# A change to a kernel

A Trainium2 kernel in raw Bass. Each change is traced through the code before it is run; then its result is given, and at the end why.

## The inputs

From the reference program:

~~~python
D_MODEL = 1024
BATCH = 1
SEQ = 128
DEPTH = 1
DEC_BATCH = 1
DEC_SEQ = 128
PAST_LEN = 128
GRID_W = 64
N_HEADS_ATT = 8
N_KV_HEADS = 2
GQA_GROUP = N_HEADS_ATT // N_KV_HEADS
DH_ATT = 64
D_ATT = N_HEADS_ATT * DH_ATT
ROPE_THETA = 10000.0
Q_BLOCK = 128
N_HEADS_M = 4
DH_M = 128
D_M = N_HEADS_M * DH_M
CHUNK = 128
D_MIX = D_ATT + D_M
N_GATE_COLS = 4 * N_HEADS_M
P_IN = D_ATT + 2 * N_KV_HEADS * DH_ATT + 4 * D_M + N_GATE_COLS
N_EXPERTS = 64
TOP_K = 8
N_GROUPS = 8
TOPK_GROUPS = 4
D_EXPERT = 256
ROUTED_SCALE = 2.5
TOKEN_BLOCK = 128
EPS = 1e-6
NEG_INIT = -1e30
kernel_name = "hybrid_mlstm_gqa_moe_diffusion_step"
_drawn_inputs = setup_inputs
def setup_inputs(seed: int = 0) -> dict:
    key = jax.random.key(seed)
    ks = jax.random.split(key, 32)
    nrm = lambda i, shape, s=1.0: jax.random.normal(ks[i], shape, jnp.float32) * s
    d = D_MODEL
    return {
        "x_prompt": nrm(0, (BATCH, SEQ, d)),
        "x_sample": nrm(1, (DEC_BATCH, DEC_SEQ, d)),
        "cache_attn_k": nrm(2, (DEC_BATCH, DEPTH, N_KV_HEADS, PAST_LEN, DH_ATT)),
        "cache_attn_v": nrm(3, (DEC_BATCH, DEPTH, N_KV_HEADS, PAST_LEN, DH_ATT)),
        "state_mlstm_c": nrm(4, (DEC_BATCH, DEPTH, 2, N_HEADS_M, DH_M, DH_M), 0.1),
        "state_mlstm_n": nrm(5, (DEC_BATCH, DEPTH, 2, N_HEADS_M, DH_M), 0.1),
        "state_mlstm_m": nrm(6, (DEC_BATCH, DEPTH, 2, N_HEADS_M), 0.5),
        "c": nrm(7, (DEC_BATCH, d)),
        "c_ctx": nrm(8, (d,)),
        "w_mod": nrm(9, (DEPTH, d, 6 * d), 0.3 * d ** -0.5),
        "b_mod": nrm(10, (DEPTH, 6 * d), 0.02),
        "norm1_w": 1.0 + nrm(11, (DEPTH, d), 0.05),
        "norm2_w": 1.0 + nrm(12, (DEPTH, d), 0.05),
        "w_in": nrm(13, (DEPTH, d, P_IN), d ** -0.5),
        "q_norm_w": 1.0 + nrm(14, (DEPTH, DH_ATT), 0.05),
        "k_norm_w": 1.0 + nrm(15, (DEPTH, DH_ATT), 0.05),
        "b_gates": nrm(16, (DEPTH, 2, 2, N_HEADS_M), 0.1) + jnp.array([0.0, 3.0], jnp.float32)[None, :, None, None],
        "m_norm_w": 1.0 + nrm(17, (DEPTH, D_M), 0.05),
        "w_out": nrm(18, (DEPTH, D_MIX, d), D_MIX ** -0.5),
        "router_w": nrm(19, (DEPTH, d, N_EXPERTS), d ** -0.5),
        "router_bias": nrm(20, (DEPTH, N_EXPERTS), 0.01),
        "w_gate": nrm(21, (DEPTH, N_EXPERTS, d, D_EXPERT), d ** -0.5),
        "w_up": nrm(22, (DEPTH, N_EXPERTS, d, D_EXPERT), d ** -0.5),
        "w_down": nrm(23, (DEPTH, N_EXPERTS, D_EXPERT, d), D_EXPERT ** -0.5),
        "ws_gate": nrm(24, (DEPTH, d, D_EXPERT), d ** -0.5),
        "ws_up": nrm(25, (DEPTH, d, D_EXPERT), d ** -0.5),
        "ws_down": nrm(26, (DEPTH, D_EXPERT, d), D_EXPERT ** -0.5),
    }
def setup_inputs(seed=0):
    import zlib
    import numpy as np
    out = dict(_drawn_inputs(seed))
    spreads = {}
    factors = {'cache_attn_k': 4.052,
     'cache_attn_v': 4.055,
     'state_mlstm_c': 5.06,
     'state_mlstm_n': 8.0,
     'state_mlstm_m': 7.33,
     'q_norm_w': 8.0,
     'm_norm_w': 8.0,
     'router_bias': 2.764}
    for name, (base, spread) in spreads.items():
        noise = np.random.default_rng([zlib.crc32(name.encode()), seed]).standard_normal(out[name].shape)
        drawn = base * np.exp(spread * noise) if base else spread * noise
        out[name] = __import__('jax').numpy.asarray(drawn.astype(out[name].dtype))
    for name, factor in factors.items():
        out[name] = (out[name] * factor).astype(out[name].dtype)
    return out
~~~

## The kernel

This version passes the check below. Parts that the changes do not touch are left out, as marked.

~~~python
from contextlib import ExitStack
import numpy as np
import concourse.bass as bass
from concourse import mybir
F32 = mybir.dt.float32
F32R = mybir.dt.float32r
I32 = mybir.dt.int32
ALU = mybir.AluOpType
ACT = mybir.ActivationFunctionType
AX = mybir.AxisListType
P = 128
NST = 2
D = 1024
KD = D // P
NH, NKV, DH = 8, 2, 64
GQ = NH // NKV
NM, DM = 4, 128
NE, TOPK, NG, TOPG = 64, 8, 8, 4
GE = NE // NG
FE = 256
JF = FE // P
# ... lines 22 to 24 left out
ROUTED_SCALE = 2.5
# ... lines 26 to 28 left out
CHUNKS = [(0, 512), (512, 272), (784, 512), (1296, 512), (1808, 512), (2320, 512)]
HEADS = [[0, 2, 4, 6, 1, 3, 5, 7], [0, 2, 1, 3, 4, 6, 5, 7]]
ROWS = 40
CAP = 64
ROUNDS = NST * P // CAP
EW = KD * FE
SLOT = 3 * EW
# ... lines 36 to 41 stand in the diff
    with ctx:
        early = ExitStack()
        late = ExitStack()
        def sb(name, shape, dt=F32, where=ctx):
            return where.enter_context(nc.sbuf_tensor(name, shape, dt))
        def sem(name):
            return ctx.enter_context(nc.semaphore(name))
        def bc(ap, axis, shape):
            return ap.unsqueeze(axis).to_broadcast(shape)
        bank = [ctx.enter_context(nc.psum_tensor(f"bank{b}", [P, 512], F32)) for b in range(8)]
        filled = [sem(f"bank{b}_filled") for b in range(8)]
# ... lines 53 to 59 stand in the diff
                     "pj5_0:4 pj5_1:5 bm0_0:6 bm0_1:7 pv0:0 pt1_0:1 pt1_1:2 pt1_2:3 pt1_3:4 rg2_0:5 rg2_1:6 "
# ... lines 61 to 67 stand in the diff
        for name, b, reads in plan:
            before[name] = n_drain[b]
# ... lines 70 to 72 left out
        def claim(name):
            if before[name]:
                nc.tensor.wait_ge(drained[where[name]], before[name])
            return bank[where[name]]
        def complete(name, ins):
            ins.then_inc(filled[where[name]], 1)
        def product(eng, name):
            eng.wait_ge(filled[where[name]], fills[name])
            return bank[where[name]]
        def drain(name, ins):
            ins.then_inc(drained[where[name]], 1)
        def evacuated(eng, name):
            eng.wait_ge(drained[where[name]], drains[name])
        ring = sb("ring", [P, NSLOT * SLOT])
        xt = sb("xt", [P, NST, D])
# ... lines 88 to 95 left out
        ccol = sb("ccol", [P, NST, KD])
# ... lines 97 to 101 left out
        modc = sb("modc", [P, 2, KD, NST])
# ... lines 103 to 128 left out
        m0 = sb("m0", [ROWS, 1], where=early)
# ... lines 130 to 148 left out
        ws = sb("ws", [P, SLOT], where=late)
        before_tok = sb("before_tok", [P, P], where=late)
        iota = sb("iota", [P, CAP], where=late)
        hhi = sb("hhi", [P, NST, KD, P], F32R, where=late)
        hlo = sb("hlo", [P, NST, KD, P], F32R, where=late)
        pone = sb("pone", [P, NST, 2, CAP], F32R, where=late)
# ... lines 155 to 160 left out
        yhi = sb("yhi", [P, 2, 512], F32R, where=late)
        ylo = sb("ylo", [P, 2, 512], F32R, where=late)
        sc = sb("sc", [P, NST, NE], where=late)
# ... lines 164 to 169 left out
        gmask = sb("gmask", [P, NST, 2, NG], where=late)
        bm = sb("bm", [P, NST, NE], where=late)
        brep = sb("brep", [P, NST, NE], where=late)
# ... lines 173 to 180 stand in the diff
        sact = xn[:, 512:1024].rearrange("p (j n) -> p j n", j=JF)
        outb = xn[:, :].rearrange("p (s d) -> p s d", s=NST)
        late.close()
        x_loaded, c_loaded, col_loaded = sem("x_loaded"), sem("c_loaded"), sem("col_loaded")
        chunk_loaded = [sem(f"chunk_loaded{i}") for i in range(4)]
        chunk_used = sem("chunk_used")
        wout_loaded = sem("wout_loaded")
        qk_loaded, grow_loaded, ml_loaded, cm_loaded = sem("qk_loaded"), sem("grow_loaded"), sem("ml_loaded"), sem("cm_loaded")
        ws_loaded, rt_loaded = sem("ws_loaded"), sem("rt_loaded")
        consts, const_masks, pick_ready = sem("consts"), sem("const_masks"), sem("pick_ready")
        late_consts = sem("late_consts")
        c_exp, c_silu = sem("c_exp"), sem("c_silu")
        sq_ready, ms_ready, sd_ready, xn_ready = sem("sq_ready"), sem("ms_ready"), sem("sd_ready"), sem("xn_ready")
        ab_ready, ab2_ready = sem("ab_ready"), sem("ab2_ready")
        qk_ms, qk_sd = sem("qk_ms"), sem("qk_sd")
        qk_ready = sem("qk_ready")
        kout_ready = sem("kout_ready")
        gates_in, lf_abs, lf_exp, lf_ln, rows_in, rows_exp, m0_set = (
            sem("gates_in"), sem("lf_abs"), sem("lf_exp"), sem("lf_ln"), sem("rows_in"), sem("rows_exp"), sem("m0_set"))
        mx_ready, p_exp, p_ready = sem("mx_ready"), sem("p_exp"), sem("p_ready")
        dlog_ready, dexp_ready, d_ready = sem("dlog_ready"), sem("dexp_ready"), sem("d_ready")
        kw_ready = sem("kw_ready")
        mw_loaded, state_out = sem("mw_loaded"), sem("state_out")
        h_ms, h_sd, o_sig, hm_ready = sem("h_ms"), sem("h_sd"), sem("o_sig"), sem("hm_ready")
        x1_ready = sem("x1_ready")
        score_ready, chosen_ready, posm_ready, cnt_ready = (
            sem("score_ready"), sem("chosen_ready"), sem("posm_ready"), sem("cnt_ready"))
        hhi_ready, ssil_ready, sact_ready, acc_ready = sem("hhi_ready"), sem("ssil_ready"), sem("sact_ready"), sem("acc_ready")
        dve_done, act_done, pool_done = sem("dve_done"), sem("act_done"), sem("pool_done")
        out_done = sem("out_done")
        gu_loaded = [sem(f"gu_loaded{s}") for s in range(NSLOT)]
        dn_loaded = [sem(f"dn_loaded{s}") for s in range(NSLOT)]
        one_ready, one_used = sem("one_ready"), sem("one_used")
        x_filled = [sem(f"xe_filled{i}") for i in range(2)]
        x_copied = [sem(f"xe_copied{i}") for i in range(2)]
        t_filled, t_copied = sem("t_filled"), sem("t_copied")
# ... lines 217 to 222 stand in the diff
            seen[key] += 1
            ins.then_inc(s, 1)
# ... lines 225 to 232 left out
        mod_first = {}
        proj_chunk = {}
        last_use = []
        used = 0
        for what in ("A0", "A1", 0, 1, 2, 3, "g1", 4, "m0", "m1", 5, "g2"):
# ... lines 238 to 242 left out
            else:
                lo, w = CHUNKS[what]
# ... lines 245 to 267 left out
        def _(sp):
            def chunk_free(i):
                if isinstance(last_use[i], str):
                    product(sp, last_use[i])
                else:
                    sp.wait_ge(chunk_used, last_use[i])
            def load_chunk(i):
                if i >= 4:
                    chunk_free(i - 4)
                for src, off, w in loads[i]:
# ... lines 278 to 285 stand in the diff
                sp.dma_start(ring[:, s * SLOT:s * SLOT + EW], gate_dram[e]).then_inc(gu_loaded[s], 16)
                sp.dma_start(ring[:, s * SLOT + EW:s * SLOT + 2 * EW], up_dram[e]).then_inc(gu_loaded[s], 16)
            def load_down(s, e):
                sp.dma_start(ring[:, s * SLOT + 2 * EW:(s + 1) * SLOT], down_dram[e]).then_inc(dn_loaded[s], 16)
# ... lines 290 to 294 left out
            product(sp, "y1_1")
            sp.wait_ge(state_out, 16 * 6)
# ... lines 297 to 307 stand in the diff
                    for s in (2 * pr, 2 * pr + 1):
                        load_gate_up(s, e0 + s)
                    sp.wait_ge(y_filled, done * 2 + (2 * pr + 2))
# ... lines 311 to 314 left out
            sp.wait_ge(cnt_ready, 1)
            cnt = sp.value_load(cint[0:1, 0:1], min_val=0, max_val=NST * P)
            for r in range(1, ROUNDS):
# ... lines 318 to 327 stand in the diff
                then_wait(pool, "pool", pool_done, ins)
            chain(pool.memset(ident[:, :], 0.0))
            pool.affine_select(out=ident[:, :], in_=ident[:, :], compare_op=ALU.not_equal, fill=1.0, base=0,
                               pattern=[[-1, P]], channel_multiplier=1).then_inc(consts, 1)
            pool.memset(ones[:, :], 1.0).then_inc(consts, 1)
# ... lines 333 to 388 left out
            pool.affine_select(out=before_tok[:, :], in_=before_tok[:, :], compare_op=ALU.is_gt, fill=0.0, base=0,
                               pattern=[[1, P]], channel_multiplier=-1).then_inc(late_consts, 1)
            pool.iota(iota[:, :], [[1, CAP]], base=0, channel_multiplier=0,
                      allow_small_or_imprecise_dtypes=True).then_inc(late_consts, 1)
# ... lines 393 to 400 stand in the diff
            def chunk_ready(i):
# ... lines 402 to 417 left out
            def mod_columns(name, buf):
                evacuated(pe, f"r{name}_0")
                evacuated(pe, f"r{name}_1")
                prod = f"c{name}" if name[0] == "A" else f"cM{name[1]}"
                ps = claim(prod)
                for k in range(KD):
                    ins = mm(ps[:, NST * k:NST * k + NST], rsb[0:BROW, buf, k::KD], pick[0:BROW, :, 0],
                             start=True, stop=True)
                complete(prod, ins)
# ... lines 427 to 435 left out
            def transpose_tokens(prefix, ready, count):
                pe.wait_ge(ready, count)
                for b in range(4):
                    ps = claim(f"{prefix}{b}")
                    for k in range(4):
                        ins = nc.tensor.transpose(ps[:, k * P:k * P + P], xnv[:, b % 2, 4 * (b // 2) + k, :], ident[:, :])
                    complete(f"{prefix}{b}", ins)
            def project(c):
                lo, w = CHUNKS[c]
                chunk_ready(proj_chunk[c])
                wv = chunk(proj_chunk[c])[:, 0:KD * w].rearrange("p (k n) -> p k n", k=KD)
# ... lines 447 to 452 stand in the diff
                pe.wait_ge(qk_ready, s + 1)
# ... lines 454 to 554 left out
            def m_out_transposes(s):
                pe.wait_ge(hm_ready, s + 1)
                ps = claim(f"hm{s}")
# ... lines 558 to 573 stand in the diff
            pe.wait_ge(gates_in, 1)
            ps = claim("gatesT")
# ... lines 576 to 621 left out
            for s in range(NST):
# ... lines 623 to 625 left out
                for n in range(2):
                    ps = claim(f"y{s}_{n}")
                    for k in range(KD):
                        ins = mm(ps[:, :], hT[:, k, s * P:s * P + P], wout[:, k, 512 * n:512 * n + 512],
                                 start=(k == 0), stop=(k == KD - 1))
# ... lines 631 to 642 stand in the diff
            for s in range(NST):
                for a in range(2):
                    ps = claim(f"hb{s}_{a}")
# ... lines 646 to 659 stand in the diff
            mm(ps[:, NE:2 * NE], ones[:, :], chosen[:, 0, :], start=True, stop=False)
            mm(ps[:, NE:2 * NE], before_tok[:, :], chosen[:, 1, :], start=False, stop=True)
            mm(ps[:, 2 * NE:3 * NE], ones[:, :], chosen[:, 0, :], start=True, stop=False)
# ... lines 663 to 677 stand in the diff
                    pe.wait_ge(posm_ready, 1)
                ps = bank[7] if half == 0 else bank[4]
                for k in range(4):
                    kk = 4 * half + k
                    for i, (s, h) in enumerate(((0, hhi), (0, hlo), (1, hhi), (1, hlo))):
                        ins = mm(ps[:, k * P:k * P + P], h[:, s, kk, :], pone[:, s, :, :].rearrange("p a b -> p (a b)"), start=(i == 0), stop=(i == 3))
                ins.then_inc(x_filled[half], 1)
            def slots_to_tokens(e, pair_no):
                pe.wait_ge(one_ready, pair_no + 1)
                for s in range(NST):
                    nc.tensor.transpose(bank[5][:, s * P:s * P + P], pone_f(s), ident[:, :])
                for s in range(NST):
                    ins = mm(bank[5][:, 256:258], pone_f(s), gate[:, s, bass.ds(e, 2)], start=(s == 0), stop=(s == 1))
# ... lines 691 to 701 stand in the diff
                        w = ring[:, base:base + 2 * EW].rearrange("p (g k f) -> p g k f", g=2, k=KD)[:, :, k, :]
# ... lines 703 to 764 stand in the diff
            pe.wait_ge(cnt_ready, 1)
# ... lines 766 to 769 left out
            pe.sem_inc(all_done, 1)
# ... lines 771 to 780 stand in the diff
            act.wait_ge(c_loaded, 32)
# ... lines 782 to 788 stand in the diff
                A(rstd[:, i, :], ss[:, i, :], ACT.Sqrt).then_inc(sd_ready, 1)
            def layer_input(prefix, a, b):
                for n in (1, 3):
# ... lines 792 to 796 left out
                    drain(f"{prefix}{n}", ins)
            def copy_out(name, dst, cols_=slice(0, 512), src_shape=None, **kw_):
# ... lines 799 to 802 left out
                drain(name, A(dst, src, ACT.Copy, **kw_))
# ... lines 804 to 812 stand in the diff
            def proj_out(c):
                lo, w = CHUNKS[c]
                copy_out(f"pj{c}_1", proj[:, 1, lo:lo + w], slice(0, w))
            def softmax_exp(s):
                nk = (s + 1) * P
                per = 512 // nk
                for h in range(NH):
# ... lines 820 to 827 left out
                    if h % per == per - 1:
                        drain(name, ins)
# ... lines 830 to 909 left out
            A(sc[:, :, :].rearrange("p s e -> p (s e)"), ps[:, 0:2 * NE], ACT.Sigmoid).then_inc(score_ready, 1)
            act.wait_ge(score_ready, 1)
            act.sem_inc(drained[where["rt"]], 1)
            for s in range(NST):
                for a in range(2):
                    ps = product(act, f"hb{s}_{a}")
                    drain(f"hb{s}_{a}", A(hhi[:, s, 4 * a:4 * a + 4, :], ps[:, :].rearrange("p (a b) -> p a b", a=4), ACT.Copy))
            ps = product(act, "sg")
            drain("sg", A(ssil[:, :, :], ps[:, :].rearrange("p (a b) -> p a b", a=JF), ACT.Silu))
            def gathered(half, n):
# ... lines 920 to 941 stand in the diff
            cnt = act.value_load(cint[0:1, 0:1], min_val=0, max_val=NST * P)
# ... lines 943 to 946 left out
        def _(dve):
            V = nc.vector
            def chain(ins):
                then_wait(dve, "dve", dve_done, ins)
# ... lines 951 to 956 left out
            def token_norm(i):
                dve.wait_ge(sq_ready, 2 * (i + 1))
                V.tensor_scalar(ss[:, i, :], ss[:, i, :], 1.0 / D, EPS, ALU.mult, ALU.add).then_inc(ms_ready, 1)
                dve.wait_ge(sd_ready, i + 1)
                chain(V.reciprocal(rstd[:, i, :], rstd[:, i, :]))
                for s in range(NST):
                    V.tensor_scalar(xnv[:, s, :, :], xt[:, s, :].rearrange("t (p k) -> t k p", k=KD),
                                    rstd[:, i, s:s + 1], None, ALU.mult).then_inc(xn_ready, 1)
            def rows_out(name, buf):
                ps = product(dve, f"r{name}_0")
                drain(f"r{name}_0", V.tensor_copy(rsb[0:BROW, buf, 0:512], ps[0:BROW, :]))
            def mod_vector(name, q, j, mc):
                ps = product(dve, name)
                drain(name, V.tensor_tensor(mc[:, q, :, :], ps[:, 0:KD * NST].rearrange("p (k s) -> p k s", k=KD),
                                            bc(bcol[:, j, :], 2, [P, KD, NST]), ALU.add))
            def mod_scale(name, i, mc, ac, ready):
                evacuated(dve, name)
                V.scalar_tensor_tensor(out=ac[:, :, :], in0=mc[:, 1, :, :], scalar=1.0,
                                       in1=bc(ncol[:, i, :], 2, [P, KD, NST]), op0=ALU.add, op1=ALU.mult).then_inc(ready, 1)
                dve.wait_ge(ready, 1)
            def layer_input(prefix, a, b):
                for n in (0, 2):
                    ps = product(dve, f"{prefix}{n}")
                    for i in range(4):
                        k = 4 * (n // 2) + i
# ... lines 982 to 992 stand in the diff
            layer_input("xT", acol, modc)
            def proj_out(c):
                lo, w = CHUNKS[c]
                ps = product(dve, f"pj{c}_0")
                drain(f"pj{c}_0", V.tensor_copy(proj[:, 0, lo:lo + w], ps[:, 0:w]))
            def qk_norm(s):
# ... lines 999 to 1004 left out
                V.tensor_scalar(ssq[:, :], ssq[:, :], 1.0 / DH, EPS, ALU.mult, ALU.add).then_inc(qk_ms, 1)
# ... lines 1006 to 1063 left out
            def softmax_norm(s):
# ... lines 1065 to 1067 left out
                pv = pw[:, 0:NH * nk].rearrange("p (h k) -> p h k", k=nk)
# ... lines 1069 to 1222 left out
            drain("nT", V.tensor_copy(nst[:, :], ps[0:NH, 0:P]))
            dve.wait_ge(o_sig, 2)
            heads_out(1)
            for s in range(NST):
                for n in range(2):
# ... lines 1228 to 1231 left out
                    drain(f"y{s}_{n}", ins)
                    evacuated(dve, f"y{s}_{n}")
                    V.tensor_tensor(xt[:, s, w], xt[:, s, w], gb[:, s, w], ALU.add).then_inc(x1_ready, 1)
# ... lines 1235 to 1241 stand in the diff
                    ins = V.max(b8[:, s, g, :], bi[:, s, g * GE:(g + 1) * GE])
            chain(ins)
            chain(V.tensor_tensor(gs[:, :, :], b8[:, :, :, 0], b8[:, :, :, 1], ALU.add))
            for s in range(NST):
# ... lines 1246 to 1256 left out
                chain(V.tensor_tensor(grp(bm), grp(bm), bc(gmask[:, s, 1, :], 2, [P, NG, GE]), ALU.add))
                chain(V.max(b8b[:, s, :], bm[:, s, :]))
# ... lines 1259 to 1271 stand in the diff
                    dve.wait_ge(drained[where[f"hb{s}_{a}"]], drains[f"hb{s}_{a}"] - 1)
                    v = slice(4 * a, 4 * a + 4)
                    ins = V.tensor_tensor(hlo[:, s, v, :], ps[:, :].rearrange("p (a b) -> p a b", a=4),
                                          hhi[:, s, v, :].bitcast(F32), ALU.subtract)
# ... lines 1276 to 1335 stand in the diff
                with dve.If(cnt > r * overflow_at):
                    all_pairs(r)
# ... lines 1338 to 1345 stand in the diff
_OUTS = [("y_prompt", (1, P, D)), ("y_sample", (1, P, D)), ("new_attn_k", (1, 1, NKV, P, DH)),
# ... lines 1347 to 1353 left out
    for axis, where in enumerate((tok // GRID_W, tok % GRID_W)):
# ... lines 1355 to 1374 left out
~~~

## The check

Each version is built for the chip and then run in the instruction-level simulator with its race detector on. The run must end, and the outputs must be finite and agree with the reference within bounds. A version can fail by a data race, a semaphore race, a deadlock, NaN or inf, wrong values, a read of memory that it has not written, or a refusal by the build. The simulator fills memory that was never written with NaN and refuses most reads of bytes that still belong to an earlier tile.

## Change 1, to the kernel above

~~~diff
--- before.py
+++ after.py
@@ -36,6 +36,7 @@
 NSLOT = 4
 CT = 4
 BROW = P // CT * (CT - 1) + NST
+SPANS = [(1, 4), (4, 8), (8, NE // 4 - 1)]
 CH = 4096
 def build(nc, t, o, overflow_at=CAP):
     ctx = ExitStack()
@@ -53,7 +54,7 @@
         drained = [sem(f"bank{b}_drained") for b in range(8)]
         def banks(text):
             return [(name, int(b), 1) for name, b in (item.split(":") for item in text.split())]
-        plan = banks("xT0:0 xT1:1 xT2:2 xT3:3 rA0_0:4 rA0_1:5 rA1_0:6 rA1_1:7 cA0:4 cA1:5 "
+        plan = banks("rA0_0:4 rA0_1:5 cA0:6 xT0:0 xT1:1 xT2:2 xT3:3 rA1_0:7 rA1_1:4 cA1:5 "
                      "pj0_0:0 pj0_1:1 pj1_0:2 pj1_1:3 pj2_0:0 pj2_1:1 gatesT:5 pj3_0:2 pj3_1:3 aq0:6 ak0:7 "
                      "rg1_0:4 rg1_1:5 cols:6 s0_0:7 s0_1:4 pj4_0:0 pj4_1:1 aq1:5 ak1:6 qm0:2 km0:3 rm0_0:7 rm0_1:4 "
                      "s1_0:0 s1_1:1 s1_2:2 s1_3:3 cM0:5 rm1_0:6 rm1_1:7 pt0_0:4 pt0_1:5 st0:6 cM1:7 "
@@ -61,7 +62,7 @@
                      "qm1:7 km1:0 pv1:1 nd0_0:2 nd0_1:3 den0:4 st1:5 bm1_0:6 bm1_1:7 c0:0 c1:1 in_0:2 in_1:3 "
                      "gg1_0:4 gg1_1:5 gg1_2:6 gg1_3:7 nT:0 nd1_0:1 nd1_1:2 den1:3 hm0:4 y0_0:5 y0_1:6 hm1:7 "
                      "y1_0:0 y1_1:4 gg2_0:1 gg2_1:2 gg2_2:3 gg2_3:7 x2T0:5 x2T1:6 x2T2:0 x2T3:4 rt:5")
-        plan += [("hb0_0", 6, 2), ("hb0_1", 4, 2), ("hb1_0", 0, 2), ("hb1_1", 1, 2), ("sg", 2, 1), ("su", 3, 1),
+        plan += [("hb0_0", 6, 2), ("hb0_1", 4, 2), ("hb1_0", 0, 2), ("hb1_1", 1, 2), ("sg", 2, 1),
                  ("pos", 7, 1)]
         where, fills, drains, before = {}, {}, {}, {}
         n_fill, n_drain = [0] * 8, [0] * 8
@@ -173,8 +174,8 @@
         b8b = sb("b8b", [P, NST, 8], where=late)
         chosen = sb("chosen", [P, NST, NE], where=late)
         gsum = sb("gsum", [P, NST, 2], where=late)
-        gate = sb("gate", [P, NST, NE + 2], where=late)
-        posm = sb("posm", [P, NE + 2, NST], where=late)
+        gate = sb("gate", [P, NST, NE], where=late)
+        posm = sb("posm", [P, NE, NST], where=late)
         cmax = sb("cmax", [P, 1], where=late)
         cint = sb("cint", [P, 1], I32, where=late)
         ssil = xn[:, 0:512].rearrange("p (j n) -> p j n", j=JF)
@@ -217,6 +218,7 @@
         e_filled, e_silu, e_act = sem("e_filled"), sem("e_silu"), sem("e_act")
         a_filled, a_copied = sem("a_filled"), sem("a_copied")
         y_filled, y_hi, y_lo = sem("y_filled"), sem("y_hi"), sem("y_lo")
+        gate_ready, su_filled = sem("gate_ready"), sem("su_filled")
         c_used, all_done, final_ready = sem("c_used"), sem("all_done"), sem("final_ready")
         seen = {"dve": 0, "act": 0, "pool": 0}
         def then_wait(eng, key, s, ins):
@@ -278,8 +280,13 @@
                     kk, n = src.shape[1], src.shape[2]
                     dst = chunk(i)[:, 0:kk * w].rearrange("p (k n) -> p k n", k=kk)[:, :, off:off + n]
                     sp.dma_start(dst, src).then_inc(chunk_loaded[i % 4], 16)
+            sp.dma_start(ccol[:, 0, :], t["c_ctx"].rearrange("(p k) -> p k", k=KD)).then_inc(c_loaded, 16)
+            sp.dma_start(ccol[:, 1, :], t["c"][0].rearrange("(p k) -> p k", k=KD)).then_inc(c_loaded, 16)
             for i in range(N_LOADS):
-                if i == proj_chunk[5]:
+                if i == mod_first["A1"]:
+                    sp.dma_start(xt[:, 0, :], t["x_prompt"][0]).then_inc(x_loaded, 16)
+                    sp.dma_start(xt[:, 1, :], t["x_sample"][0]).then_inc(x_loaded, 16)
+                if i == mod_first["m0"]:
                     sp.dma_start(wout, t["w_out"][0].rearrange("(k p) n -> p k n", p=P)).then_inc(wout_loaded, 16)
                 load_chunk(i)
             def load_gate_up(s, e):
@@ -297,11 +304,11 @@
             sp.wait_ge(drained[where["y1_1"]], drains["y1_1"])
             sp.wait_ge(x1_ready, 4)
             sp.dma_start(ws[:, 0:EW], t["ws_gate"][0].rearrange("(p k) f -> p (k f)", k=KD)).then_inc(ws_loaded, 16)
-            sp.dma_start(ws[:, EW:2 * EW], t["ws_up"][0].rearrange("(p k) f -> p (k f)", k=KD)).then_inc(ws_loaded, 16)
-            sp.dma_start(ws[:, 2 * EW:3 * EW], t["ws_down"][0].rearrange("(p j) n -> p (j n)", j=JF)).then_inc(ws_loaded, 16)
             for s in range(2, NSLOT):
                 load_gate_up(s, s)
                 load_down(s, s)
+            sp.dma_start(ws[:, EW:2 * EW], t["ws_up"][0].rearrange("(p k) f -> p (k f)", k=KD)).then_inc(ws_loaded, 16)
+            sp.dma_start(ws[:, 2 * EW:3 * EW], t["ws_down"][0].rearrange("(p j) n -> p (j n)", j=JF)).then_inc(ws_loaded, 16)
             def refill(e0, done):
                 for pr in range(NSLOT // 2):
                     sp.wait_ge(e_filled, done + (pr + 1))
@@ -318,10 +325,11 @@
                 with sp.If(cnt > r * overflow_at):
                     with sp.Fori(0, NE // NSLOT) as g:
                         refill(g * NSLOT, g * (NSLOT // 2) + (r * NE - NSLOT) // 2)
-            sp.wait_ge(final_ready, 4)
-            sp.dma_start(o["y_prompt"][0], outb[:, 0, :]).then_inc(out_done, 16)
-            sp.dma_start(o["y_sample"][0], outb[:, 1, :]).then_inc(out_done, 16)
-            sp.wait_ge(out_done, 32)
+            for i, (n, s) in enumerate(((1, 0), (1, 1), (0, 0), (0, 1))):
+                w = slice(512 * n, 512 * n + 512)
+                sp.wait_ge(final_ready, i + 1)
+                sp.dma_start(o["y_sample" if s else "y_prompt"][0][:, w], outb[:, s, w]).then_inc(out_done, 16)
+            sp.wait_ge(out_done, 64)
         @block.gpsimd
         def _(pool):
             def chain(ins):
@@ -393,8 +401,6 @@
             chain(pool.memset(tri[:, :, :], 1.0))
             pool.affine_select(out=tri[:, :, :], in_=tri[:, :, :], compare_op=ALU.is_gt, fill=0.0, base=0,
                                pattern=[[1, NG], [-1, NG]], channel_multiplier=0).then_inc(late_consts, 1)
-            pool.memset(posm[:, :, :], -1.0).then_inc(late_consts, 1)
-            pool.memset(gate[:, :, :], 0.0).then_inc(late_consts, 1)
         @block.tensor
         def _(pe):
             mm = nc.tensor.matmul
@@ -447,6 +453,8 @@
                 for s in range(NST):
                     ps = claim(f"pj{c}_{s}")
                     for k in range(KD):
+                        if c == 0 and k % 4 == 0:
+                            evacuated(pe, f"xT{s + k // 2}")
                         ins = mm(ps[:, 0:w], hT[:, k, s * P:s * P + P], wv[:, k, :], start=(k == 0), stop=(k == KD - 1))
                     complete(f"pj{c}_{s}", ins)
             def qk_transposes(s):
@@ -558,16 +566,14 @@
                 for h in range(NM):
                     ins = nc.tensor.transpose(ps[:, h * P:h * P + P], hs[:, s, h * DM:h * DM + DM], ident[:, :])
                 complete(f"hm{s}", ins)
-            pe.wait_ge(consts, 2)
-            transpose_tokens("xT", xn_ready, 2)
             pe.wait_ge(c_silu, 1)
             pe.wait_ge(pick_ready, 2)
             mod_rows("A0")
+            mod_columns("A0", 0)
+            pe.wait_ge(consts, 2)
+            transpose_tokens("xT", xn_ready, 2)
             mod_rows("A1")
-            mod_columns("A0", 0)
             mod_columns("A1", 1)
-            for b in range(4):
-                evacuated(pe, f"xT{b}")
             project(0)
             project(1)
             project(2)
@@ -631,12 +637,12 @@
                     complete(f"y{s}_{n}", ins)
             mod_spread("g2", 1)
             transpose_tokens("x2T", xn_ready, 4)
-            for b in range(4):
-                evacuated(pe, f"x2T{b}")
             pe.wait_ge(rt_loaded, 32)
             ps = claim("rt")
             for s in range(NST):
                 for k in range(KD):
+                    if k % 4 == 0:
+                        evacuated(pe, f"x2T{s + k // 2}")
                     ins = mm(ps[:, s * NE:(s + 1) * NE], hT[:, k, s * P:s * P + P], rw[:, k, :],
                              start=(k == 0), stop=(k == KD - 1))
             complete("rt", ins)
@@ -646,14 +652,14 @@
                     for k in range(4):
                         ins = nc.tensor.transpose(ps[:, k * P:k * P + P], hT[:, 4 * a + k, s * P:s * P + P], ident[:, :])
                     complete(f"hb{s}_{a}", ins)
-            pe.wait_ge(ws_loaded, 48)
-            for name, off in (("sg", 0), ("su", EW)):
-                ps = claim(name)
+            def shared_product(ps, off):
                 w = ws[:, off:off + EW].rearrange("p (k f) -> p k f", k=KD)
                 for j in range(JF):
                     for k in range(KD):
                         ins = mm(ps[:, j * 256:(j + 1) * 256], w[:, k, j::JF], hT[:, k, :], start=(k == 0), stop=(k == KD - 1))
-                complete(name, ins)
+                return ins
+            pe.wait_ge(ws_loaded, 16)
+            complete("sg", shared_product(claim("sg"), 0))
             pe.wait_ge(chosen_ready, 1)
             ps = claim("pos")
             mm(ps[:, 0:NE], before_tok[:, :], chosen[:, 0, :], start=True, stop=True)
@@ -663,15 +669,20 @@
             ins = mm(ps[:, 2 * NE:3 * NE], ones[:, :], chosen[:, 1, :], start=False, stop=True)
             complete("pos", ins)
             acc = [[bank[0], bank[1]], [bank[2], bank[3]]]
-            pe.wait_ge(sact_ready, 1)
-            for name in ("hb1_0", "hb1_1", "sg", "su"):
+            for name in ("hb1_0", "hb1_1", "sg"):
                 evacuated(pe, name)
-            wd = ws[:, 2 * EW:].rearrange("p (j n) -> p j n", j=JF)
-            for s in range(NST):
-                for n in range(2):
-                    for j in range(JF):
-                        mm(acc[s][n][:, :], sact[:, j, s * P:s * P + P], wd[:, j, 512 * n:512 * n + 512],
-                           start=(j == 0), stop=False, skip_group_check=True)
+            def shared_up(gathers):
+                pe.wait_ge(x_copied[0], gathers)
+                pe.wait_ge(ws_loaded, 48)
+                shared_product(bank[7], EW).then_inc(su_filled, 1)
+                pe.wait_ge(sact_ready, 1)
+            def shared_down():
+                wd = ws[:, 2 * EW:].rearrange("p (j n) -> p j n", j=JF)
+                for s in range(NST):
+                    for n in range(2):
+                        for j in range(JF):
+                            mm(acc[s][n][:, :], sact[:, j, s * P:s * P + P], wd[:, j, 512 * n:512 * n + 512],
+                               start=False, stop=False, skip_group_check=True)
             def gather(half, pair_no):
                 if half == 0:
                     pe.wait_ge(one_ready, pair_no + 1)
@@ -691,11 +702,11 @@
                 ins.then_inc(t_filled, 1)
             def pone_f(s):
                 return pone[:, s, :, :].rearrange("p a b -> p (a b)").bitcast(F32)
-            def gate_up(par, n_pair, n_gather, n_load):
+            def gate_up(par, n_pair, n_load):
                 for j in range(2):
                     pe.wait_ge(gu_loaded[2 * par + j], n_load * 32 + 32)
-                pe.wait_ge(x_copied[0], n_gather + 1)
-                pe.wait_ge(x_copied[1], n_gather + 1)
+                pe.wait_ge(x_copied[0], n_pair + 1)
+                pe.wait_ge(x_copied[1], n_pair + 1)
                 for k in range(KD):
                     for j in range(2):
                         base = (2 * par + j) * SLOT
@@ -703,62 +714,69 @@
                         ins = mm(bank[6][j * CAP:(j + 1) * CAP, :], xe[:, k, j * CAP:(j + 1) * CAP], w,
                                  start=(k == 0), stop=(k == KD - 1))
                 ins.then_inc(e_filled, 1)
-            def combine(par, n_pair):
+            def combine(par, n_pair, first=False):
                 for i, n in enumerate((1, 0)):
                     pe.wait_ge(y_hi, n_pair * 2 + (i + 1))
                     pe.wait_ge(y_lo, n_pair * 2 + (i + 1))
                     for s in range(NST):
                         for y in (yhi, ylo):
                             ins = mm(acc[s][n][:, :], ptone[:, par, s * P:s * P + P], y[:, n, :],
-                                     start=False, stop=False, skip_group_check=True)
+                                     start=(first and y is yhi), stop=False, skip_group_check=True)
                 ins.then_inc(c_used, 1)
-            def down(par, n_pair, n_gather, n_load):
+            def down(par, n_pair, n_load, last):
                 for i, n in enumerate((1, 0)):
                     if i == 0:
                         for j in range(2):
                             pe.wait_ge(dn_loaded[2 * par + j], n_load * 16 + 16)
                         pe.wait_ge(a_copied, n_pair + 1)
-                        pe.wait_ge(t_copied, n_gather + 2)
-                    else:
-                        pe.wait_ge(x_copied[1], n_gather + 2)
+                        if not last:
+                            pe.wait_ge(t_copied, n_pair + 2)
+                    elif not last:
+                        pe.wait_ge(x_copied[1], n_pair + 2)
                     for f in range(JF):
                         for j in range(2):
                             wdn = expert_tiles(2 * par + j)[2]
                             ins = mm(bank[4 + n][j * CAP:(j + 1) * CAP, :], actT[:, f, j * CAP:(j + 1) * CAP],
                                      wdn[:, f, 512 * n:512 * n + 512], start=(f == 0), stop=(f == JF - 1))
                     ins.then_inc(y_filled, 1)
-            def pair(par, e, n_pair, n_gather, n_load, before):
-                gate_up(par, n_pair, n_gather, n_load)
+            def pair(par, e, n_pair, n_load, before=True, starts=False, last=False):
+                gate_up(par, n_pair, n_load)
                 if before:
-                    combine(1 - par, n_pair - 1)
-                slots_to_tokens(e + 2, n_gather + 1)
-                gather(0, n_gather + 1)
+                    combine(1 - par, n_pair - 1, starts)
+                if not last:
+                    slots_to_tokens(e + 2, n_pair + 1)
+                    gather(0, n_pair + 1)
                 pe.wait_ge(e_act, n_pair + 1)
                 for f in range(JF):
                     ins = nc.tensor.transpose(bank[6][:, f * P:f * P + P], act_e[:, f::JF], ident[:, :])
                 ins.then_inc(a_filled, 1)
-                gather(1, n_gather + 1)
-                down(par, n_pair, n_gather, n_load)
+                if not last:
+                    gather(1, n_pair + 1)
+                down(par, n_pair, n_load, last)
             def all_pairs(r):
-                pairs, gathers = r * (NE // 2), r * (NE // 2 + 1)
+                pairs = r * (NE // 2)
                 if r == 0:
                     pe.wait_ge(hhi_ready, 1)
                     for name in ("rt", "hb0_0", "hb0_1", "pos"):
                         evacuated(pe, name)
-                else:
-                    pe.wait_ge(t_copied, gathers)
-                    pe.wait_ge(x_copied[0], gathers)
-                    pe.wait_ge(x_copied[1], gathers)
-                slots_to_tokens(0, gathers)
-                gather(0, gathers)
-                gather(1, gathers)
-                pe.wait_ge(t_copied, gathers + 1)
+                gather(0, pairs)
+                gather(1, pairs)
+                pe.wait_ge(gate_ready, 1)
+                slots_to_tokens(0, pairs)
+                pe.wait_ge(t_copied, pairs + 1)
                 for par in range(2):
-                    pair(par, 2 * par, par + pairs, par + gathers, r * (NE // 4), par > 0)
-                with pe.Fori(1, NE // 4) as it:
-                    for par in range(2):
-                        done = it * 2 + par
-                        pair(par, it * 4 + 2 * par, done + pairs, done + gathers, it + r * (NE // 4), True)
+                    pair(par, 2 * par, par + pairs, r * (NE // 4), before=par > 0, starts=(r == 0))
+                for lo, hi in SPANS:
+                    if r == 0 and lo == SPANS[1][0]:
+                        shared_up(2 * lo + 1)
+                    if r == 0 and lo == SPANS[2][0]:
+                        shared_down()
+                    with pe.Fori(lo, hi) as it:
+                        for par in range(2):
+                            pair(par, it * 4 + 2 * par, it * 2 + par + pairs, it + r * (NE // 4))
+                for par in range(2):
+                    n = NE // 2 - 2 + par
+                    pair(par, 2 * n, n + pairs, (r + 1) * (NE // 4) - 1, last=par == 1)
                 combine(1, pairs + NE // 2 - 1)
                 pe.wait_ge(c_used, pairs + NE // 2)
             all_pairs(0)
@@ -771,10 +789,6 @@
         @block.scalar
         def _(act):
             A = nc.scalar.activation
-            act.dma_start(ccol[:, 0, :], t["c_ctx"].rearrange("(p k) -> p k", k=KD)).then_inc(c_loaded, 16)
-            act.dma_start(ccol[:, 1, :], t["c"][0].rearrange("(p k) -> p k", k=KD)).then_inc(c_loaded, 16)
-            act.dma_start(xt[:, 0, :], t["x_prompt"][0]).then_inc(x_loaded, 16)
-            act.dma_start(xt[:, 1, :], t["x_sample"][0]).then_inc(x_loaded, 16)
             act.dma_start(bcol[:, :, :], t["b_mod"][0].rearrange("(j p k) -> p j k", j=6, k=KD)).then_inc(col_loaded, 16)
             act.dma_start(ncol[:, 0, :], t["norm1_w"][0].rearrange("(p k) -> p k", k=KD)).then_inc(col_loaded, 16)
             act.dma_start(ncol[:, 1, :], t["norm2_w"][0].rearrange("(p k) -> p k", k=KD)).then_inc(col_loaded, 16)
@@ -782,7 +796,9 @@
             A(cexp[:, :, :], ccol[:, :, :], ACT.Exp, scale=-1.0).then_inc(c_exp, 1)
             def token_norm(i):
                 for s in range(NST):
-                    if i == 1:
+                    if i == 0:
+                        act.wait_ge(x_loaded, 32)
+                    else:
                         act.wait_ge(x1_ready, 2 * (s + 1))
                     A(xnv[:, s, :, :], xt[:, s, :], ACT.Square, accum_out=ss[:, i, s:s + 1]).then_inc(sq_ready, 1)
                 act.wait_ge(ms_ready, i + 1)
@@ -804,9 +820,8 @@
             def rows_out(name, buf):
                 ps = product(act, f"r{name}_1")
                 drain(f"r{name}_1", A(rsb[0:BROW, buf, 512:1024], ps[0:BROW, :], ACT.Copy))
-            act.wait_ge(x_loaded, 32)
+            rows_out("A0", 0)
             token_norm(0)
-            rows_out("A0", 0)
             rows_out("A1", 1)
             act.wait_ge(ab_ready, 1)
             layer_input("xT", acol, modc)
@@ -920,22 +935,24 @@
                 act.wait_ge(x_filled[half], n)
                 A(xe[:, 4 * half:4 * half + 4, :], bank[7 if half == 0 else 4][:, :].rearrange("p (a b) -> p a b", a=4),
                   ACT.Copy).then_inc(x_copied[half], 1)
-            def pair(par, n_pair, n_gather):
+            def pair(par, n_pair, last=False):
                 act.wait_ge(e_filled, n_pair + 1)
                 A(sil[:, :], bank[6][:, 0:FE], ACT.Silu).then_inc(e_silu, 1)
-                gathered(0, n_gather + 2)
-                gathered(1, n_gather + 2)
+                if not last:
+                    gathered(0, n_pair + 2)
+                    gathered(1, n_pair + 2)
                 for i, n in enumerate((1, 0)):
                     act.wait_ge(y_filled, n_pair * 2 + (i + 1))
                     A(yhi[:, n, :], bank[4 + n][:, :], ACT.Copy, scale=gslot[:, par:par + 1]).then_inc(y_hi, 1)
             def all_pairs(r):
-                n_g = r * (NE // 2 + 1)
-                gathered(0, n_g + 1)
-                gathered(1, n_g + 1)
-                with act.Fori(0, NE // 4) as it:
+                pairs = r * (NE // 2)
+                gathered(0, pairs + 1)
+                gathered(1, pairs + 1)
+                with act.Fori(0, NE // 4 - 1) as it:
                     for par in range(2):
-                        done = it * 2 + par
-                        pair(par, done + r * (NE // 2), done + n_g)
+                        pair(par, it * 2 + (par + pairs))
+                for par in range(2):
+                    pair(par, NE // 2 - 2 + par + pairs, last=par == 1)
             evacuated(act, "pos")
             all_pairs(0)
             act.wait_ge(cnt_ready, 1)
@@ -982,11 +999,11 @@
                         ins = V.tensor_scalar(hT[:, k, 0:P], ps[:, i * P:i * P + P],
                                               a[:, k, 0:1], b[:, 0, k, 0:1], ALU.mult, ALU.add)
                     drain(f"{prefix}{n}", ins)
+            rows_out("A0", 0)
+            dve.wait_ge(col_loaded, 48)
+            mod_vector("cA0", 0, 0, modc)
             token_norm(0)
-            dve.wait_ge(col_loaded, 48)
-            rows_out("A0", 0)
             rows_out("A1", 1)
-            mod_vector("cA0", 0, 0, modc)
             mod_vector("cA1", 1, 1, modc)
             evacuated(dve, "cA0")
             mod_scale("cA1", 0, modc, acol, ab_ready)
@@ -1235,7 +1252,7 @@
             token_norm(1)
             layer_input("x2T", acol2, modc2)
             dve.wait_ge(score_ready, 1)
-            dve.wait_ge(late_consts, 5)
+            dve.wait_ge(late_consts, 3)
             chain(V.tensor_tensor(bi[:, :, :], sc[:, :, :], bc(rb[:, :], 1, [P, NST, NE]), ALU.add))
             for s in range(NST):
                 for g in range(NG):
@@ -1259,13 +1276,6 @@
                 chain(V.match_replace(brep[:, s, :], b8b[:, s, :], bm[:, s, :], 3.0e38))
             chain(V.tensor_tensor(chosen[:, :, :], brep[:, :, :], bm[:, :, :], ALU.not_equal))
             V.sem_inc(chosen_ready, 1)
-            gv = gate[:, :, 0:NE]
-            chain(V.tensor_tensor(gv, sc[:, :, :], chosen[:, :, :], ALU.mult))
-            chain(V.tensor_reduce(gsum[:, :, 0], gv, AX.X, ALU.add))
-            chain(V.reciprocal(gsum[:, :, 1], gsum[:, :, 0]))
-            for s in range(NST):
-                ins = V.tensor_scalar(gate[:, s, 0:NE], gate[:, s, 0:NE], gsum[:, s, 1:2], ROUTED_SCALE, ALU.mult, ALU.mult)
-            chain(ins)
             for s in range(NST):
                 for a in range(2):
                     ps = product(dve, f"hb{s}_{a}")
@@ -1276,60 +1286,73 @@
                     drain(f"hb{s}_{a}", ins)
             evacuated(dve, "hb1_1")
             V.sem_inc(hhi_ready, 1)
+            def one_hots(e):
+                pv = posm[:, bass.ds(e, 2), :]
+                V.tensor_tensor(pone[:, :, :, :].rearrange("p s e c -> p e s c"), bc(iota[:, :], 1, [P, 4, CAP]).rearrange("p (a b) c -> p a b c", a=2),
+                                bc(pv, 3, [P, 2, NST, CAP]), ALU.is_equal).then_inc(one_ready, 1)
             ps = product(dve, "pos")
             pm = posm[:, 0:NE, :].rearrange("p e s -> p s e")
             chain(V.scalar_tensor_tensor(out=pm, in0=ps[:, 0:2 * NE].rearrange("p (s e) -> p s e", s=2), scalar=1.0,
                                          in1=chosen[:, :, :], op0=ALU.add, op1=ALU.mult))
-            chain(V.tensor_scalar(pm, pm, -1.0, None, ALU.add))
+            V.tensor_scalar(pm, pm, -1.0, None, ALU.add).then_inc(posm_ready, 1)
+            dve.wait_ge(posm_ready, 1)
+            one_hots(0)
             chain(V.tensor_reduce(cmax[:, :], ps[:, 2 * NE:3 * NE], AX.X, ALU.max))
             chain(V.tensor_copy(cint[:, :], cmax[:, :]))
             V.sem_inc(cnt_ready, 1)
-            V.sem_inc(posm_ready, 1)
             V.sem_inc(drained[where["pos"]], 1)
-            def one_hots(e):
-                pv = posm[:, bass.ds(e, 2), :]
-                V.tensor_tensor(pone[:, :, :, :].rearrange("p s e c -> p e s c"), bc(iota[:, :], 1, [P, 4, CAP]).rearrange("p (a b) c -> p a b c", a=2),
-                                bc(pv, 3, [P, 2, NST, CAP]), ALU.is_equal).then_inc(one_ready, 1)
-            one_hots(0)
-            ps = product(dve, "su")
-            evacuated(dve, "sg")
-            drain("su", V.tensor_tensor(sact[:, :, :], ps[:, :].rearrange("p (a b) -> p a b", a=JF), ssil[:, :, :], ALU.mult))
-            evacuated(dve, "su")
-            V.sem_inc(sact_ready, 1)
+            gv = gate[:, :, :]
+            chain(V.tensor_tensor(gv, sc[:, :, :], chosen[:, :, :], ALU.mult))
+            chain(V.tensor_reduce(gsum[:, :, 0], gv, AX.X, ALU.add))
+            chain(V.reciprocal(gsum[:, :, 1], gsum[:, :, 0]))
+            for s in range(NST):
+                ins = V.tensor_scalar(gate[:, s, :], gate[:, s, :], gsum[:, s, 1:2], ROUTED_SCALE, ALU.mult, ALU.mult)
+            ins.then_inc(gate_ready, 1)
             def turned(par):
                 V.tensor_copy(ptone[:, par, :], bank[5][:, 0:256])
                 V.tensor_copy(gslot[0:CAP, par:par + 1], bank[5][0:CAP, 256:257])
                 V.tensor_copy(gslot[CAP:P, par:par + 1], bank[5][CAP:P, 257:258]).then_inc(t_copied, 1)
-            def pair(par, e, n_pair, n_gather):
-                dve.wait_ge(x_filled[1], n_gather + 1)
-                one_hots(e + 2)
+            def pair(par, e, n_pair, last=False):
+                if not last:
+                    dve.wait_ge(x_filled[1], n_pair + 1)
+                    dve.wait_ge(t_filled, n_pair + 1)
+                    one_hots(e + 2)
                 dve.wait_ge(e_silu, n_pair + 1)
                 V.tensor_tensor(act_e[:, :], bank[6][:, FE:2 * FE], sil[:, :], ALU.mult).then_inc(e_act, 1)
-                dve.wait_ge(t_filled, n_gather + 2)
-                turned(1 - par)
+                if not last:
+                    dve.wait_ge(t_filled, n_pair + 2)
+                    turned(1 - par)
                 dve.wait_ge(a_filled, n_pair + 1)
                 V.tensor_copy(actT[:, :, :].rearrange("p a b -> p (a b)"), bank[6][:, 0:JF * 2 * CAP]).then_inc(a_copied, 1)
                 for i, n in enumerate((1, 0)):
                     dve.wait_ge(y_hi, n_pair * 2 + (i + 1))
                     V.scalar_tensor_tensor(out=ylo[:, n, :], in0=bank[4 + n][:, :], scalar=gslot[:, par:par + 1],
                                            in1=yhi[:, n, :].bitcast(F32), op0=ALU.mult, op1=ALU.subtract).then_inc(y_lo, 1)
+            def shared_act():
+                dve.wait_ge(su_filled, 1)
+                evacuated(dve, "sg")
+                V.tensor_tensor(sact[:, :, :], bank[7][:, :].rearrange("p (a b) -> p a b", a=JF), ssil[:, :, :],
+                                ALU.mult).then_inc(sact_ready, 1)
             def all_pairs(r):
-                n_g = r * (NE // 2 + 1)
+                pairs = r * (NE // 2)
                 if r:
-                    dve.wait_ge(one_ready, n_g)
-                    chain_free = V.tensor_scalar(posm[:, :, :], posm[:, :, :], -float(CAP), None, ALU.add)
-                    chain_free.then_inc(posm_ready, 1)
+                    dve.wait_ge(one_ready, pairs)
+                    V.tensor_scalar(posm[:, :, :], posm[:, :, :], -float(CAP), None, ALU.add).then_inc(posm_ready, 1)
                     dve.wait_ge(posm_ready, r + 1)
-                    dve.wait_ge(x_filled[1], n_g)
+                    dve.wait_ge(x_filled[1], pairs)
+                    dve.wait_ge(t_filled, pairs)
                     one_hots(0)
-                dve.wait_ge(t_filled, n_g + 1)
-                if r:
-                    dve.wait_ge(c_used, r * (NE // 2))
+                dve.wait_ge(t_filled, pairs + 1)
                 turned(0)
-                with dve.Fori(0, NE // 4) as it:
-                    for par in range(2):
-                        done = it * 2 + par
-                        pair(par, it * 4 + 2 * par, done + r * (NE // 2), done + n_g)
+                for lo, hi in [(0, SPANS[0][1])] + SPANS[1:]:
+                    if r == 0 and lo == SPANS[1][0]:
+                        shared_act()
+                    with dve.Fori(lo, hi) as it:
+                        for par in range(2):
+                            pair(par, it * 4 + 2 * par, it * 2 + (par + pairs))
+                for par in range(2):
+                    n = NE // 2 - 2 + par
+                    pair(par, 2 * n, n + pairs, last=par == 1)
             all_pairs(0)
             cnt = dve.value_load(cint[0:1, 0:1], min_val=0, max_val=NST * P)
             for r in range(1, ROUNDS):
@@ -1338,8 +1361,8 @@
             dve.wait_ge(all_done, 1)
             for i in range(4):
                 evacuated(dve, f"gg2_{i}")
-            for s in range(NST):
-                for n in range(2):
+            for n in (1, 0):
+                for s in range(NST):
                     w = slice(512 * n, 512 * n + 512)
                     chain(V.tensor_tensor(outb[:, s, w], bank[2 * s + n][:, :], gb[:, s, w], ALU.mult))
                     V.tensor_tensor(outb[:, s, w], outb[:, s, w], xt[:, s, w], ALU.add).then_inc(final_ready, 1)
~~~

### Trace

**Step 1. Hunks in order.**
- `SPANS = [(1, 4), (4, 8), (8, 15)]` is new.
- The plan puts rA0 and cA0 before xT, and drops `su` from bank 3.
- `gate` and `posm` lose two columns. Semaphores `gate_ready` and `su_filled` are new.
- SP now issues the `ccol` and `xt` loads, and `wout` moves to `mod_first["m0"]`.
- The `ws_up` and `ws_down` loads follow the loads of slots 2 and 3. The output leaves in four pieces.
- Pool drops two memsets.
- PE: finer `evacuated` waits, the A0 columns first, and `ws_loaded` waited at 16. Shared up and down move among the experts, `combine` gets `first`, and the extra 33rd gather of a round goes.
- ACT and DVE reorder to match. `shared_act` is new and the final loop runs n = 1 first.

**Step 2. Early plan.** The PE order is rA0, cA0, xT, rA1, cA1, the plan's order. `rA1_1` takes bank 4 after `rA0_0`, and cA1 takes bank 5 after `rA0_1`; each claim waits for those drains. DVE runs `rows_out("A0")`, cA0, `token_norm(0)`, `rows_out("A1")`. ACT runs `rows_out("A0")`, `token_norm(0)`, `rows_out("A1")`. Can these circle? cA0 needs both halves of the A0 rows, and xT needs `xn_ready`, which needs `x_loaded`. SP issues x after the A0 chunks, whose reuse needs only PE's A0 rows. There is no cycle. The bodies that fill `mod_first` and define `wout` are left out.

**Step 3. Finer evacuation.** `evacuated(pe, f"xT{s + k // 2}")` at k = 0 and 4 gives xT0, xT2 for s = 0 and xT1, xT3 for s = 1. `transpose_tokens` puts token tile b%2 and columns from 4*(b//2) into buffer b, so each wait names the writer of the `hT` columns read. The same holds for x2T before `rt`, and hb follows all four.

**Step 4. Removed memsets.** `late_consts` falls from 5 to 3, matching two lost increments. Does anything read unwritten `gate` or `posm`? DVE writes all 64 columns of each. The largest expert index is at pair 30: e = 60, `one_hots(62)`, `bass.ds(62, 2)`, in range. Pair 31 is `last` and reads no further. PE waits `gate_ready` before `gate` is read.

**Step 5. Bank 3 without `su`.** `acc[1][1]` is bank 3, last held by gg2_2, and its claim is gone. The first write is `combine(0, 0, True)`, after `y_hi` and `y_lo`. These come from ACT and DVE instructions that follow all their earlier evacuations. ScalarE and VectorE queues are strict FIFO, and GpSimd cannot touch PSUM, so whichever of the two drained gg2_2 is covered.

**Step 6. Accumulation flags.** Pair 0 has `before=False`; pair 1 calls `combine(0, 0, True)`. Each of the four banks gets start on its yhi product and none on ylo. The Trainium skill's page on PSUM says a first matmul clears bits over the whole bank; each acc bank holds one group, so nothing else is lost. `shared_down` then adds with `start=False` to set bits. Round 1 passes `starts=False`, which keeps the sums.

**Step 7. Expert counts.** Round 0 has `one_hots(0)` plus pairs 0 to 30, so 32 of each of `one_ready`, `x_filled` and `t_filled`. `t_copied` reaches 32 too, one from `turned(0)` and 31 from pairs. Thus `pairs = 32*r` is a correct base.

Pair 0: `gate_up` waits `x_copied` 1, and `down` waits `t_copied` 2 and `x_copied[1]` 2. Middle pair 16 (it = 8, par 0): e = 32, waits 17 and 18. Pair 31 waits 32 and omits the later waits, and bank 5's last `turned` was already waited in pair 30. Loads: n_load is 0, then it, then 15, giving `gu_loaded` up to 512.

At the start of round 1 gather writes banks 7 and 4. `gate_up(31)` waited `x_copied` 32, and `combine(31)` waited the reads of banks 4 and 5. The dropped `c_used` wait on DVE is replaced by `t_filled` at pairs + 1, since those transposes follow the last combine on PE.

**Step 8. One-hot reuse.** The new order gathers first, then turns. DVE now waits `x_filled[1]` and `t_filled` at n + 1 before overwriting `pone`; both readers are covered.

**Step 9. Shared up in bank 7.** Before it = 4, pairs 0 to 7 have issued gathers 0 to 8. `shared_up(9)` waits `x_copied[0]` 9, so bank 7 is copied. PE then waits `sact_ready`, which DVE raises after pair 7, whose inputs PE already issued. Gather 9 comes after that. `sact` and `ssil` lie in `xn`, whose next write is `outb` after `all_done`. No conflict or deadlock appears.

**Step 10. `ws_loaded`.** SP issues `ws[:, 0:EW]` with `ws_loaded, 16`. It then issues `load_gate_up` and `load_down` for slots 2 and 3, which contain only `dma_start` lines. The `ws_up` and `ws_down` loads follow, each with `.then_inc(ws_loaded, 16)`. No SP wait stands between them, so all three can be in flight on one semaphore.

Earlier PE waited for 48, the total. Now `pe.wait_ge(ws_loaded, 16)` precedes the `sg` product over `ws[:, 0:EW]`. Can 16 be reached by other increments? The Trainium skill's page on DMA says the 16 engines finish independently, that completion is not FIFO per issuing engine, and that two DMAs in flight sharing one semaphore let a wait pass before the first has landed. For example 14 from `ws_gate` plus 2 from `ws_up` make 16.

Is there another order? PE's preceding waits concern `rt_loaded`, `hT` and banks; none names the `ws_gate` transfer. SP issues `ws_up` without knowing that PE passed 16. The slot loads between them delay `ws_up` in time but order nothing. The printed waits on `gu_loaded`, `c_loaded`, `x_loaded` and `out_done` ask for the full total issued so far, and `refill` waits `e_filled` before reloading gate and up. This wait alone is partial.

**Step 11. Remaining places.** The later wait for 48 is the full total. The output waits i + 1 on `final_ready` follow DVE's order (1,0), (1,1), (0,0), (0,1), and `out_done` 64 matches four pieces. `cnt_ready` and the drained count of bank 7 come after the chained `cmax` read.

**Step 12. Weighing.** Values, banks and counts hold. The one fault is the wait for 16 on a semaphore that three unordered transfers raise: a wait that different increments can meet, with `ws_gate` possibly unfinished. It is structural, whatever the timing, and a race detector should name it at the `sg` product. The doubt is whether the detector treats transfers of one queue as ordered. The forecast is a semaphore race.

Verdict before the run: it fails with a semaphore race (chance of passing: 30 in 100).

### Result

The version failed with a semaphore race.

~~~text
SemaphoreRace: PE (I-1179) waits for semaphore $129 ws_loaded >= 16, which can be met by SP (I-104) (incremented it to 16) and also by SP (I-112) (incremented it to 48): on hardware the wait may pass after either.
~~~

## Trying a fix

Step 10 found this: I-104 is the `ws_gate` load, raising `ws_loaded` to 16; I-112, raising it to 48, is the `ws_down` load; I-1179 is PE's partial wait. The later two transfers need their own semaphore, with 32 before `shared_product(bank[7], EW)`, so each wait asks a full total.

~~~diff
--- before.py
+++ after.py
@@ -189,4 +189,5 @@
         qk_loaded, grow_loaded, ml_loaded, cm_loaded = sem("qk_loaded"), sem("grow_loaded"), sem("ml_loaded"), sem("cm_loaded")
         ws_loaded, rt_loaded = sem("ws_loaded"), sem("rt_loaded")
+        ws_rest_loaded = sem("ws_rest_loaded")
         consts, const_masks, pick_ready = sem("consts"), sem("const_masks"), sem("pick_ready")
         late_consts = sem("late_consts")
@@ -308,6 +309,6 @@
                 load_gate_up(s, s)
                 load_down(s, s)
-            sp.dma_start(ws[:, EW:2 * EW], t["ws_up"][0].rearrange("(p k) f -> p (k f)", k=KD)).then_inc(ws_loaded, 16)
-            sp.dma_start(ws[:, 2 * EW:3 * EW], t["ws_down"][0].rearrange("(p j) n -> p (j n)", j=JF)).then_inc(ws_loaded, 16)
+            sp.dma_start(ws[:, EW:2 * EW], t["ws_up"][0].rearrange("(p k) f -> p (k f)", k=KD)).then_inc(ws_rest_loaded, 16)
+            sp.dma_start(ws[:, 2 * EW:3 * EW], t["ws_down"][0].rearrange("(p j) n -> p (j n)", j=JF)).then_inc(ws_rest_loaded, 16)
             def refill(e0, done):
                 for pr in range(NSLOT // 2):
@@ -674,5 +675,5 @@
             def shared_up(gathers):
                 pe.wait_ge(x_copied[0], gathers)
-                pe.wait_ge(ws_loaded, 48)
+                pe.wait_ge(ws_rest_loaded, 32)
                 shared_product(bank[7], EW).then_inc(su_filled, 1)
                 pe.wait_ge(sact_ready, 1)
~~~

Only the `ws_gate` transfer now raises `ws_loaded`, so 16 means that it has landed. The up and down transfers raise a semaphore of their own to 32, which PE awaits before reading either. The cost is one semaphore; the message's index 129 and the declarations after it leave the total likely below 256. The remaining risk is a second fault in the reordered expert pairs, where the printed counts and bank handovers agree. Chance of passing: 84 in 100.

The patched version passed the check.

The run confirms that the cause in step 10 was right and that no second fault stops the check; the patched version was not run on a chip. The patch cures the fault: `ws_rest_loaded` takes the later two transfers away from the wait for 16. It adds no order between engines, keeps the early `sg` product and every other part of the change, and costs one semaphore. The printed waits show no other place to mend.

## Why change 1 failed

The rule: a wait for a partial count of a semaphore shared by several DMAs is safe only if every increment that it does not count is ordered after the wait, or after the increments that it counted. The increments of the `ws_up` and `ws_down` loads are ordered after neither. By the Trainium skill's page on DMA, transfers that share a semaphore finish engine by engine, so a chip could be harmed too: `sg` could read gate weights that have not landed. Before the change PE waited for the full total, which protected all three loads.

The trace in hindsight. Step 10 decided it. The result settles the doubt in step 12, "whether the detector treats transfers of one queue as ordered", for this wait: it does not take that order as protection here. Of the other steps, the numbers recounted here hold: 32 gathers a round and `gu_loaded` up to 512 in step 7, `shared_up(9)` in step 9. Step 2, on the chunk order, and step 5, on who drains `gg2_2`, rest partly on left-out lines; the patched version keeps both places and passes. Step 8's "The new order gathers first, then turns" is true of the start of a round only: inside a pair `slots_to_tokens` still comes before both gathers, and the two waits of DVE cover either order.

To carry over. Where a wait asks a semaphore shared by several DMAs for a partial count, check that each increment which it does not count is ordered after the wait, or after the increments that it counts; if one is ordered after neither, the partial count does not say which transfer landed.
